# A change to a kernel

A Trainium2 kernel in Tile for eight cores. Each change is traced through the code before it is run; then its result is given, and at the end why.

## The inputs

From the reference program:

~~~python
D_MODEL = 1024
BATCH = 1
SEQ = 2048
DEPTH = 1
CHUNK = 64
BAND_PREV = 8
BAND = (BAND_PREV + 1) * CHUNK
REL_CLIP = 256
N_REL = REL_CLIP + CHUNK
W_A = D_MODEL // 2
HEAD_A = 64
H_A = W_A // HEAD_A
W_B = D_MODEL // 2
HEAD_B = 64
H_B = W_B // HEAD_B
DECAY_LORA = 64
A_LORA = 64
GATE_LORA = 128
D_FF = 4 * D_MODEL
ATT_COLS = 3 * W_A
RWKV_COLS = 3 * W_B + DECAY_LORA + A_LORA + GATE_LORA
GATE_COLS = 2 * D_MODEL
IN_COLS = ATT_COLS + RWKV_COLS + GATE_COLS
RMS_EPS = 1e-6
GN_EPS = HEAD_B * 1e-5
NEG_INF = -1e30
kernel_name = "chunked_attn_rwkv7_gated_hybrid"
_drawn_inputs = setup_float32
def setup_float32(seed: int = 0) -> dict:
    key = jax.random.key(0)
    ks = jax.random.split(key, 24)
    L = DEPTH
    def nrm(k, shape, scale):
        return jax.random.normal(k, shape, jnp.float32) * scale
    return {
        "x": nrm(ks[0], (BATCH, SEQ, D_MODEL), 1.0),
        "pre_mix_g": 1.0 + nrm(ks[1], (L, D_MODEL), 0.05),
        "w_in": nrm(ks[2], (L, D_MODEL, IN_COLS), D_MODEL ** -0.5),
        "gate_bias": nrm(ks[3], (L, GATE_COLS), 0.1),
        "rel_bias": nrm(ks[4], (L, H_A, N_REL), 0.5),
        "shift_mu": jax.random.uniform(ks[5], (L, RWKV_COLS), jnp.float32),
        "w0": jax.random.uniform(ks[6], (L, W_B), jnp.float32, -5.0, 0.5),
        "w2": nrm(ks[7], (L, DECAY_LORA, W_B), 0.1),
        "a0": nrm(ks[8], (L, W_B), 0.1),
        "a2": nrm(ks[9], (L, A_LORA, W_B), A_LORA ** -0.5),
        "g2": nrm(ks[10], (L, GATE_LORA, W_B), GATE_LORA ** -0.5),
        "k_k": 0.85 + nrm(ks[11], (L, W_B), 0.05),
        "k_a": 1.0 + nrm(ks[12], (L, W_B), 0.05),
        "r_k": nrm(ks[13], (L, H_B, HEAD_B), 0.1),
        "ln_x_w": 1.0 + nrm(ks[14], (L, W_B), 0.05),
        "ln_x_b": nrm(ks[15], (L, W_B), 0.05),
        "proj_a": nrm(ks[16], (L, W_A, D_MODEL), W_A ** -0.5),
        "proj_b": nrm(ks[17], (L, W_B, D_MODEL), W_B ** -0.5),
        "w_out": nrm(ks[18], (L, D_MODEL, D_MODEL), D_MODEL ** -0.5),
        "post_mix_g": 1.0 + nrm(ks[19], (L, D_MODEL), 0.05),
        "pre_ffn_g": 1.0 + nrm(ks[20], (L, D_MODEL), 0.05),
        "w_up": nrm(ks[21], (L, D_MODEL, D_FF), D_MODEL ** -0.5),
        "w_down": nrm(ks[22], (L, D_FF, D_MODEL), D_FF ** -0.5),
        "post_ffn_g": 1.0 + nrm(ks[23], (L, D_MODEL), 0.05),
    }
def setup_float32(seed=0):
    import zlib
    import numpy as np
    out = dict(_drawn_inputs(seed))
    spreads = {}
    factors = {}
    for name, (base, spread) in spreads.items():
        noise = np.random.default_rng([zlib.crc32(name.encode()), seed]).standard_normal(out[name].shape)
        drawn = base * np.exp(spread * noise) if base else spread * noise
        out[name] = __import__('jax').numpy.asarray(drawn.astype(out[name].dtype))
    for name, factor in factors.items():
        out[name] = (out[name] * factor).astype(out[name].dtype)
    return out
def setup_inputs():
    return {k: jnp.asarray(v).astype(jnp.bfloat16) for k, v in setup_float32(0).items()}
~~~

## The kernel

This version passes the check below. Parts that the changes do not touch are left out, as marked.

~~~python
from contextlib import ExitStack
import ml_dtypes
import numpy as np
import concourse.bass as bass
import concourse.tile as tile
from concourse import mybir
from concourse.replica_groups import PhysicalAddress, get_dma_mask_from_physical, logical_to_physical_core_id
BF = mybir.dt.bfloat16
F32 = mybir.dt.float32
ACT = mybir.ActivationFunctionType
ALU = mybir.AluOpType
AX = mybir.AxisListType
RG = [list(range(8))]
# ... lines 14 to 17 left out
def _tables():
# ... lines 19 to 24 left out
    for b in (1, 2, 4, 8, 16, 32):
        s, t = i[:, None], i[None, :]
        m = ((s // (2 * b) == t // (2 * b)) & (s % (2 * b) < b) & (t % (2 * b) >= b)).astype(np.float32)
        lv.append(m if b == 1 else m.T[:, i % (2 * b) < b])
# ... lines 29 to 41 left out
    off, cols = {}, []
    o = 0
    for k, v in parts.items():
        off[k] = (o, v.shape[1])
        o += v.shape[1]
        cols.append(v)
    return off, np.concatenate(cols, 1).astype(np.float32)
# ... lines 49 to 56 left out
def kernel(tc, ins, outs):
    nc = tc.nc
    V, S, G, T, SY = nc.vector, nc.scalar, nc.gpsimd, nc.tensor, nc.sync
    ctx = ExitStack()
    with ctx:
        pid = SY.partition_id()
        vpid = V.partition_id()
        pers = ctx.enter_context(tc.sbuf_pool(name="pers", bufs=1))
        stp = ctx.enter_context(tc.sbuf_pool(name="stp", bufs=4))
        wp = ctx.enter_context(tc.sbuf_pool(name="wp", bufs=6))
        off, tabv = _tables()
        ntab = tabv.shape[1]
# ... lines 69 to 72 left out
        gpost = pers.tile([128, 2, 1024], BF, name="gpost")
# ... lines 74 to 77 left out
        def pmm(nm, dt=F32, cols=512):
            return ps.tile([128, cols], dt, name=nm, tag="mm", bufs=2)
        def prw(nm, dt=F32, cols=512):
            return ps.tile([128, cols], dt, name=nm, tag="rw", bufs=3)
        def b2(nm, shape=(128, 4, 256), dt=BF):
            return wk.tile(list(shape), dt, name=nm, tag="b2", bufs=11)
# ... lines 84 to 86 left out
        for t in range(2):
            SY.dma_start(out=xt[:, t, :], in_=x_d[0, bass.ds(pid * 256 + t * 128, 128), :])
        SY.dma_start(out=xprev[:], in_=x_d[0, bass.ds((pid * 256 + 2047) % 2048, 1), :])
        ctab = pers.tile([128, 16], F32, name="ctab")
        SY.dma_start(out=ctab[:], in_=core_d[bass.ds(pid, 1), :].to_broadcast([128, 16]))
        identt = pers.tile([128, 128], BF, name="ident")
        S.dma_start(out=identt[:], in_=tab_d[:, 0:128])
        ident = identt[:]
        gst = pers.tile([22, 128], BF, name="gst")
        S.dma_start(out=gst[0:8, :], in_=ins["pre_mix_g"][:].flatten().rearrange("(r p) -> r p", p=128))
        S.dma_start(out=gst[8:22, :], in_=ins["shift_mu"][:].flatten().rearrange("(r p) -> r p", p=128))
        r8 = b2("r8", (8, 320))
        S.dma_start(out=r8[:], in_=ins["rel_bias"][0])
# ... lines 100 to 102 left out
        G.memset(mhalf[:], -0.5)
        ones = pers.tile([128, 128], F32, name="ones")
        G.memset(ones[:], 1.0)
# ... lines 106 to 122 left out
        def load_next():
# ... lines 124 to 128 left out
            a, b = src.shape[1], src.shape[2]
            W[nm] = w[:, 0:a * b].rearrange("p (a b) -> p a b", a=a)
            SY.dma_start(out=W[nm], in_=src)
# ... lines 132 to 134 left out
        for nm, n in (("w0", 4), ("a0", 4), ("k_k", 4), ("k_a", 4), ("gate_bias", 16),
# ... lines 136 to 139 left out
            G.dma_start(out=vst[o:o + n, :], in_=src)
# ... lines 141 to 143 left out
        G.dma_start(out=vst2[:], in_=ins["pre_ffn_g"][:].flatten().rearrange("(r p) -> r p", p=128))
# ... lines 145 to 147 left out
        V.tensor_copy(out=grev[:, 0:384], in_=r8[:, 319:320].to_broadcast([8, 384]))
        V.tensor_copy(out=grev[:, 383:703], in_=r8[:, ::-1])
        V.tensor_copy(out=grev[:, 703:768], in_=r8[:, 0:1].to_broadcast([8, 65]))
        g_d = nc.dram_tensor("g_dram", [8, 768], BF)
        lw = b2("lw", (128, 2, 512))
        SY.dma_start(out=g_d[:, :], in_=grev[:])
        SY.dma_start(out=lw[0:64, 0, :], in_=ins["w2"][0])
        SY.dma_start(out=lw[64:128, 0, :], in_=ins["a2"][0])
        SY.dma_start(out=lw[:, 1, :], in_=ins["g2"][0])
        load_next()
        SY.dma_start(out=tab[:], in_=tab_d[:, :])
# ... lines 159 to 161 left out
        SY.dma_start(out=bias[:], in_=bass.AP(g_d, 0, [[1, 128], [768, 8], [1, 640]]))
# ... lines 163 to 174 left out
        V.tensor_copy(out=vec1[:], in_=gps[:, 0:22])
# ... lines 176 to 188 left out
        V.tensor_scalar(out=omu, in0=smu, scalar1=-1.0, scalar2=1.0, op0=ALU.mult, op1=ALU.add)
        def late_vectors():
# ... lines 191 to 195 left out
            V.tensor_scalar(out=ohka, in0=vv("k_a"), scalar1=-0.5, scalar2=1.0, op0=ALU.mult, op1=ALU.add)
# ... lines 197 to 199 left out
        def rms_part(msq, n, epsv):
            ms = stp.tile([128, 1], F32, name="ms")
            G.tensor_scalar(out=ms[0:n], in0=msq, scalar1=epsv, scalar2=None, op0=ALU.add)
            return ms
        def rms_rstd(dst, msq, n, epsv):
            ms = rms_part(msq, n, epsv)
            G.tensor_tensor(out=dst, in0=ms[0:n], in1=mhalf[0:n, 0:1], op=ALU.pow)
        def rsqrt_dve(x, n, fill=()):
            t = stp.tile([128, n], mybir.dt.int32, name="rq_t", tag=f"rqt{n}", bufs=2)
            V.tensor_scalar(out=t[:], in0=x.bitcast(mybir.dt.int32), scalar1=1, scalar2=None, op0=ALU.logical_shift_right)
            y = stp.tile([128, n], mybir.dt.int32, name="rq_y", tag=f"rqy{n}", bufs=2)
            V.tensor_scalar(out=y[:], in0=t[:], scalar1=-1.0, scalar2=float(0x5F3759DF), op0=ALU.mult, op1=ALU.add)
            yf, a = y[:].bitcast(F32), t[:].bitcast(F32)
            fill = list(fill)
            for _ in range(2):
# ... lines 215 to 220 left out
                V.scalar_tensor_tensor(out=yf, in0=a, scalar=1.5, in1=yf, op0=ALU.add, op1=ALU.mult)
# ... lines 222 to 228 left out
        def head_rsqrt(hs, scale, add, floor, fill=()):
            xs = stp.tile([128, 16], F32, name="hsx", bufs=2)
            if floor is not None:
                V.tensor_scalar(out=xs[:], in0=hs[:, 0:16], scalar1=floor, scalar2=None, op0=ALU.max)
            else:
                V.tensor_scalar(out=xs[:], in0=hs[:, 0:16], scalar1=scale, scalar2=add, op0=ALU.mult, op1=ALU.add)
            y = rsqrt_dve(xs[:], 16, fill)
            yb_ = stp.tile([128, 16], BF, name="hsy", bufs=2)
            V.tensor_copy(out=yb_[:], in_=y)
            return yb_
        def head_rows(yb_, nm, sign):
            tp_ = prw(nm + "_t", BF, 1024)
            T.transpose(tp_[0:16, 0:128], yb_[:], ident)
            r16 = stp.tile([16, 128], BF, name="hsr", bufs=2)
            S.activation(out=r16[:], in_=tp_[0:16, 0:128], func=ACT.Copy, scale=sign)
# ... lines 244 to 249 left out
        ss = [stp.tile([128, 1], F32, name="ss") for _ in range(2)]
        rs = [stp.tile([128, 1], F32, name="rs") for _ in range(2)]
        ssp = stp.tile([128, 1], F32, name="ssp")
        rp = stp.tile([128, 1], F32, name="rp")
        rpb = stp.tile([128, 1], BF, name="rpb")
        S.activation(out=junk[:], in_=xt[:, 0, :], func=ACT.Square, scale=1.0 / 32, accum_out=ss[0][:])
        V.tensor_tensor_reduce(out=junk2[:], in0=xt[:, 1, :], in1=xt[:, 1, :], scale=1.0 / 1024, scalar=0.0,
                               op0=ALU.mult, op1=ALU.add, accum_out=ss[1][:])
        S.activation(out=junk[0:1, :], in_=xprev[:], func=ACT.Square, scale=1.0 / 32, accum_out=ssp[0:1])
        xns = []
        for t in range(2):
            rms_rstd(rs[t][:], ss[t][:], 128, 1e-6)
            xn = b2("xn", (128, 1024))
            V.tensor_scalar(out=xn[:], in0=xt[:, t, :], scalar1=rs[t][:], scalar2=None, op0=ALU.mult)
            xns.append(xn)
        rms_rstd(rp[0:1], ssp[0:1], 1, 1e-6)
        G.tensor_tensor(out=rpb[0:1], in0=rp[0:1], in1=ctab[0:1, 0:1], op=ALU.mult)
        warm_up(10)
        for t in range(2):
# ... lines 269 to 274 left out
            for kt in range(5, 8):
                S.activation(out=hT[:, kt, 1 + t * 128:129 + t * 128], in_=pt2[:, kt * 128:(kt + 1) * 128], func=ACT.Copy, scale=gpre[:, kt:kt + 1])
# ... lines 277 to 281 left out
        for kt in range(8):
            T.matmul(pp[:, kt:kt + 1], lhsT=xprev[0:1, kt * 128:(kt + 1) * 128], rhs=rpb[0:1, :], start=True, stop=True)
        V.tensor_tensor(out=hT[:, :, 0:1], in0=pp[:, 0:8].unsqueeze(2), in1=gpre.unsqueeze(2), op=ALU.mult)
        def proj_tile(w, ci, dst, m):
# ... lines 286 to 289 left out
            S.activation(out=tmp[:], in_=p[:, 0:256], func=ACT.Copy, scale=smu[:, m:m + 1])
            V.scalar_tensor_tensor(out=dst, in0=p[:, 1:257], scalar=omu[:, m:m + 1], in1=tmp[:], op0=ALU.mult, op1=ALU.add)
# ... lines 292 to 301 left out
        S.activation(out=cwa[0:64, :], in_=cwa[0:64, :], func=ACT.Tanh)
        S.activation(out=cg[:], in_=cg[:], func=ACT.Tanh, scale=0.5)
        V.tensor_scalar(out=cg[:], in0=cg[:], scalar1=0.5, scalar2=0.5, op0=ALU.mult, op1=ALU.add)
# ... lines 305 to 308 left out
        G.memset(cs[:, :, 0:1], 0.0)
        qz = wk.tile([128, 4, 2, 256], BF, name="qz")
        sA = b2("sA")
        def decay_half(p2):
# ... lines 313 to 318 left out
            for q in range(2):
                p = p2 * 2 + q
                th = wk.tile([128, 256], F32, name="th", bufs=2)
                S.activation(out=th[:], in_=zw[:, q * 256:(q + 1) * 256], func=ACT.Tanh, scale=0.5, bias=hw0[:, p:p + 1])
                S.activation(out=sA[:, p, :], in_=za[:, q * 256:(q + 1) * 256], func=ACT.Tanh, scale=0.5, bias=ha0[:, p:p + 1])
                for c in range(2):
                    V.tensor_tensor_scan(out=cs[:, p * 2 + c, 1:129], data0=ones[:], data1=th[:, c * 128:(c + 1) * 128],
                                         initial=0.0, op0=ALU.add, op1=ALU.add)
                G.tensor_scalar(out=k2[:, p, :], in0=sA[:, p, :], scalar1=hka[:, p:p + 1], scalar2=ohka[:, p:p + 1], op0=ALU.mult, op1=ALU.add)
        for p in range(4):
            proj_tile(W["k"], p, kT[:, p, :], 4 + p)
            V.tensor_scalar(out=kkr[:, p, :], in0=kT[:, p, :], scalar1=vv("k_k", p), scalar2=None, op0=ALU.mult)
            if p:
                S.activation(out=sq[:, p - 1, :], in_=kkr[:, p - 1, :], func=ACT.Square)
# ... lines 333 to 335 left out
        S.activation(out=sq[:, 3, :], in_=kkr[:, 3, :], func=ACT.Square)
# ... lines 337 to 354 left out
        V.tensor_copy(out=cme[:].rearrange("p c a -> p a c"), in_=cs[:, :, 64:129:64])
        V.tensor_tensor(out=cs[:], in0=cs[:], in1=cme[:, 0, :].unsqueeze(2).to_broadcast([128, 8, 129]), op=ALU.subtract)
        ER = wk.tile([128, 8, 130], BF, name="ER")
        S.activation(out=ER[:, :, 0:129], in_=cs[:], func=ACT.Exp, scale=-0.5 * DC)
        EK = b2("EK", (128, 8, 128))
        S.activation(out=EK[:], in_=cs[:, :, 1:129], func=ACT.Exp, scale=0.5 * DC)
        elme = wk.tile([128, 2, 8], F32, name="elme")
        S.activation(out=elme[:], in_=cme[:], func=ACT.Exp, scale=-0.5 * DC)
        elm, elc = elme[:, 0, :], elme[:, 1, :]
        inv = head_rsqrt(hs_sq, None, None, 1e-24, fill=[
            lambda: V.tensor_tensor(out=k2[:], in0=k2[:], in1=kT[:], op=ALU.mult),
            lambda: V.tensor_scalar(out=sA[:], in0=sA[:], scalar1=-0.5, scalar2=-0.5, op0=ALU.mult, op1=ALU.add)])
        pv0 = value_mm(0)
        S.activation(out=kv_mine[:, 1024:1536], in_=pv0[:], func=ACT.Copy)
        pv1 = value_mm(1)
        S.activation(out=kv_mine[:, 1536:2048], in_=pv1[:], func=ACT.Copy)
# ... lines 371 to 384 left out
        V.tensor_tensor(out=AR[:, :, 0, :], in0=v8(kkn), in1=ER[:, :, 0:128], op=ALU.mult)
        V.tensor_tensor(out=bb[:], in0=kkn[:], in1=sA[:], op=ALU.mult)
        proj_tile(W["r"], 2, rT[:, 2, :], 2)
        V.tensor_tensor(out=Bc[:], in0=v8(bb), in1=EK[:], op=ALU.mult)
        proj_tile(W["r"], 3, rT[:, 3, :], 3)
        V.tensor_tensor(out=Kc[:], in0=v8(k2), in1=EK[:], op=ALU.mult)
        V.tensor_tensor(out=AR[:, :, 1, :], in0=v8(rT), in1=ER[:, :, 1:129], op=ALU.mult)
        def bias_mask(i):
            qt, h = divmod(i, 8)
            bm = wk.tile([128, 640], BF, name="bm", bufs=4)
            G.tensor_tensor(out=bm[:].rearrange("p (a k) -> p a k", a=5), in0=bias[:, h, :].rearrange("p (a k) -> p a k", a=5),
                            in1=ctab[:, 1 + qt * 5:6 + qt * 5].unsqueeze(2).to_broadcast([128, 5, 128]), op=ALU.add)
            return bm
        kv_all = nc.dram_tensor("kv_all", [8, 128, 2048], BF)
        with tc.collective(replica_groups=RG, shared_outs=[kv_all[:, :, :]], sems=1) as cc:
            (recv,) = cc.sems
            inc = cc.remote_dma_broadcast_einops(kv_all[:, :, :], kv_mine[:], remote_sem=recv, repeat="R p f -> S R p f")
            cc.wait_inc(recv, inc, acquire=[kv_all[:, :, :]])
        prevkv = wk.tile([128, 2, 2048], BF, name="prevkv")
        G.memset(qz[0:64, :, 1, :], 0.0)
        G.memset(qz[64:128, :, 0, :], 0.0)
        for s in range(2):
            SY.dma_start(out=prevkv[:, s, :], in_=kv_all[bass.ds((pid + 6 + s) % 8, 1), :, :].rearrange("r p f -> p (r f)"))
# ... lines 408 to 415 left out
        G.tensor_tensor(out=Au[:], in0=AR[:, :, 0, :], in1=elm_b, op=ALU.mult)
        G.memset(bias[64:128, :, 576:640], NEG)
        G.memset(bias[0:64, :, 0:64], NEG)
        vT = b2("vT")
        Aall = wk.tile([128, 16, 512], BF, name="Aall")
        def amat(pc):
            pa = [prw("pA"), prw("pA")]
            for e in range(2):
                es = slice(64 * e, 64 * e + 64)
                T.matmul(pa[e][:, 0:256], lhsT=Bc[es, pc, :], rhs=AR[es, pc, :, :].rearrange("p a t -> p (a t)"), start=True, stop=True)
                T.matmul(pa[e][:, 256:512], lhsT=Kc[es, pc, :], rhs=AR[es, pc, :, :].rearrange("p a t -> p (a t)"), start=True, stop=True)
            for e in range(2):
                if e == 1:
                    S.activation(out=Aall[:, pc * 2 + e, :], in_=pa[e][:], func=ACT.Copy)
                    (G if pc < 7 else V).tensor_tensor(out=Aall[:, pc * 2 + e, :], in0=Aall[:, pc * 2 + e, :], in1=tb("mask4"), op=ALU.mult)
                else:
                    V.tensor_tensor(out=Aall[:, pc * 2 + e, :], in0=pa[e][:], in1=tb("mask4"), op=ALU.mult)
        def qproj(p):
# ... lines 434 to 436 left out
            for e in range(2):
                es = slice(64 * e, 64 * e + 64)
                S.activation(out=qz[es, p, e, :].rearrange("p (t q) -> p t q", t=2)[:, :, ::-1],
                             in_=pj[es, 0:256].rearrange("p (t q) -> p t q", t=2), func=ACT.Copy, scale=0.125)
        gq = list(range(16))
        gcur = []
        def half_gate():
# ... lines 444 to 447 left out
            if not gcur:
                gcur.append(pmm("pg"))
# ... lines 450 to 459 left out
            S.activation(out=gate[:, gi, :], in_=pj[:, 0:256], func=ACT.Tanh, scale=0.5, bias=hgb[:, gi:gi + 1])
# ... lines 461 to 490 left out
        def bonus_rk():
            for p in range(4):
                G.tensor_scalar(out=bon[:, p, :], in0=rT[:, p, :], scalar1=vv("r_k", p), scalar2=None, op0=ALU.mult)
            G.tensor_tensor(out=bon[:], in0=bon[:], in1=k2[:], op=ALU.mult)
# ... lines 495 to 501 left out
        def out_scales():
            for p in range(4):
                G.tensor_scalar(out=wg[:, p, :], in0=gT[:, p, :], scalar1=vv("ln_x_w", p), scalar2=None, op0=ALU.mult)
                G.tensor_scalar(out=bv[:, p, :], in0=bv[:, p, :], scalar1=vv("ln_x_b", p), scalar2=None, op0=ALU.add)
            G.tensor_tensor(out=bv[:], in0=bv[:], in1=gT[:], op=ALU.mult)
# ... lines 507 to 514 left out
        def att_scores(i):
# ... lines 516 to 531 left out
            V.tensor_tensor_reduce(out=sb[:], in0=sc[:, 0:640], in1=bms.pop(i)[:], scale=-1.0, scalar=3.0e38,
                                   op0=ALU.add, op1=ALU.min, accum_out=nm[:])
# ... lines 534 to 536 left out
        def att_exp(i):
# ... lines 538 to 542 left out
            S.activation(out=P[:], in_=sb[:], func=ACT.Exp, scale=-1.0, bias=nm[:], accum_out=rsum[:, i % 2:i % 2 + 1])
# ... lines 544 to 611 left out
        def inv_init(g):
# ... lines 613 to 615 left out
            V.tensor_tensor(out=U[:], in0=M[:], in1=idb, op=ALU.add)
# ... lines 617 to 654 left out
        def inv_T(l, g):
# ... lines 656 to 660 left out
            V.tensor_tensor(out=halves(Tt, b, 0), in0=pT_[:, 0:256].rearrange("p (n b) -> p n b", b=b), in1=halves(Tt, b, 0), op=ALU.add)
# ... lines 662 to 690 left out
        G.tensor_tensor(out=Bh[:], in0=Bc[:], in1=ere_b, op=ALU.mult)
        bms.update({i: bias_mask(i) for i in range(2, 4)})
        G.tensor_tensor(out=Kh[:], in0=Kc[:], in1=ere_b, op=ALU.mult)
# ... lines 694 to 717 left out
        def sum_mn(p):
            TX = TXs[p]
            mp = prw("mp")
            for c in range(2):
                for e in range(2):
                    j = c * 2 + e
                    es = slice(64 * e, 64 * e + 64)
# ... lines 725 to 738 left out
        G.tensor_tensor(out=Dg[:], in0=tb("dstack").unsqueeze(1).to_broadcast([128, 8, 64]),
# ... lines 740 to 743 left out
        for n, (l, g) in enumerate(slots):
# ... lines 745 to 747 left out
            if n == 13:
                SY.dma_start(out=gpost[:, 0, :], in_=ins["post_mix_g"][0:1, :].to_broadcast([128, 1024]))
                SY.dma_start(out=gpost[:, 1, :], in_=ins["post_ffn_g"][0:1, :].to_broadcast([128, 1024]))
                G.tensor_tensor(out=Ru[:], in0=AR[:, :, 1, :], in1=elm_b, op=ALU.mult)
# ... lines 752 to 785 left out
        for p in range(4):
            for e in range(2):
                es = slice(64 * e, 64 * e + 64)
# ... lines 789 to 791 left out
        S.activation(out=mn_mine[:, :, 0:64], in_=cpv[:, :, 0:64], func=ACT.Copy)
        V.tensor_tensor(out=mn_mine[:, :, 64:128], in0=cpv[:, :, 64:128], in1=MN[:, :, 1, 64:128], op=ALU.add)
        mn_all = W["mn"][:].rearrange("p (r f) -> p r f", r=8)
        mnm = mn_mine[:].rearrange("p a b -> p (a b)")
        with tc.collective(replica_groups=RG, shared_outs=[mn_all], sems=1) as cc:
            (recv,) = cc.sems
            inc = cc.remote_dma_broadcast_einops(mn_all, mnm, remote_sem=recv, repeat="R p f -> S p R f")
            cc.wait_inc(recv, inc, acquire=[mn_all])
        Yc = wk.tile([128, 8, 128], F32, name="Yc", tag="f4", bufs=1)
        out_scales()
        def queries(p):
            TX = TXs[p]
            qp = prw("qp")
            for c in range(2):
                for e in range(2):
                    u = (p * 2 + c) * 2 + e
                    j = c * 2 + e
                    es = slice(64 * e, 64 * e + 64)
# ... lines 810 to 812 left out
            V.tensor_tensor(out=QT[:, 2 * p:2 * p + 2, :], in0=qp[:, 0:256].rearrange("p (c t) -> p c t", c=2),
                            in1=Ru[:, 2 * p:2 * p + 2, :], op=ALU.add)
            V.tensor_copy(out=Yc[:, 2 * p:2 * p + 2, :], in_=qp[:, 256:512].rearrange("p (c t) -> p c t", c=2))
        G.tensor_scalar(out=gate[:, 0:8, :], in0=gate[:, 0:8, :], scalar1=1.0, scalar2=None, op0=ALU.add)
# ... lines 817 to 840 left out
        def merge_a_out(m):
            pc_ = b2("pAs", (128, 2, 256))
            S.activation(out=pc_[:], in_=pas[m].rearrange("p (m t) -> p m t", m=2), func=ACT.Copy)
            G.tensor_tensor(out=mA[:, m:m + 2, :], in0=gate[:, m:m + 2, :], in1=pc_[:], op=ALU.mult)
        mnv = mn_all.rearrange("p r (a b) -> p r a b", a=4)
        S.activation(out=Sall[:, 1, :].rearrange("p (a i) -> p a i", a=4), in_=mnv[:, 0, :, 64:128], func=ACT.Copy)
        for r in range(1, 7):
            so = Sall[:, r + 1, :].rearrange("p (a i) -> p a i", a=4)
            sp = prw("sp")
            for p in range(4):
                for e in range(2):
                    es = slice(64 * e, 64 * e + 64)
                    T.matmul(sp[es, p * 64:(p + 1) * 64], lhsT=mnv[es, r, p, 0:64],
                             rhs=mnv[es, 0, p, 64:128] if r == 1 else Sall[es, r, p * 64:(p + 1) * 64], start=True, stop=True)
            V.tensor_tensor(out=so, in0=sp[:, 0:256].rearrange("p (a i) -> p a i", a=4), in1=mnv[:, r, :, 64:128], op=ALU.add)
# ... lines 856 to 870 left out
        V.tensor_copy(out=So[:, 0, :], in_=Sall[:, bass.ds(vpid, 1), :].rearrange("p r f -> p (r f)"))
        merge_a(1)
        merge_a(2)
        sp = prw("s1")
        for p in range(4):
            for e in range(2):
                es = slice(64 * e, 64 * e + 64)
                T.matmul(sp[es, p * 64:(p + 1) * 64], lhsT=MN[es, p, 0, 0:64], rhs=So[es, 0, p * 64:(p + 1) * 64], start=True, stop=True)
        V.tensor_tensor(out=So[:, 1, :].rearrange("p (a i) -> p a i", a=4), in0=sp[:, 0:256].rearrange("p (a i) -> p a i", a=4),
                        in1=MN[:, :, 0, 64:128], op=ALU.add)
        merge_a(3)
        yT = b2("yT")
        for p2 in range(2):
            yp = prw("yp")
            for q in range(2):
                p = p2 * 2 + q
                for c in range(2):
                    for e in range(2):
                        es = slice(64 * e, 64 * e + 64)
                        T.matmul(yp[es, q * 256 + c * 128:q * 256 + (c + 1) * 128], lhsT=So[es, c, p * 64:(p + 1) * 64],
                                 rhs=QT[es, 2 * p + c, :], start=True, stop=True)
            V.tensor_tensor(out=yT[:, p2 * 2:p2 * 2 + 2, :].rearrange("p a t -> p (a t)"), in0=yp[:],
                            in1=Yc[:, 4 * p2:4 * p2 + 4, :].rearrange("p a t -> p (a t)"), op=ALU.add)
        merge_a_out(0)
        merge_a_out(2)
        yc = b2("yc")
        ysq = b2("ysq")
        cens = []
        for p2 in range(2):
            cp = prw("cen")
            for q in range(2):
                T.matmul(cp[:, q * 256:(q + 1) * 256], lhsT=tb("cmat"), rhs=yT[:, p2 * 2 + q, :], start=True, stop=True)
            cpv = cp[:].rearrange("p (a t) -> p a t", a=2)
            S.activation(out=ysq[:, p2 * 2:p2 * 2 + 2, :], in_=cpv, func=ACT.Square)
            cens.append(cpv)
        def gn_weight(p2):
            V.tensor_tensor(out=yc[:, p2 * 2:p2 * 2 + 2, :], in0=cens[p2], in1=wg[:, p2 * 2:p2 * 2 + 2, :], op=ALU.mult)
        gn_weight(0)
        merge_a(4)
        hs_gn = head_sums(ysq, "gn")
        rst = head_rsqrt(hs_gn, 1.0 / 64, 64e-5, None)
        gn_weight(1)
        merge_a(5)
        merge_a(6)
        merge_a(7)
        merge_a_out(4)
        rst16 = head_rows(rst, "gn", 1.0)
        merge_a_out(6)
        for c in range(2):
            ib = prw("gnb")
            cs_ = slice(c * 128, (c + 1) * 128)
            for p in range(4):
                T.matmul(ib[:, p * 128:(p + 1) * 128], lhsT=tb("selt")[0:16, (2 * p + c) * 128:(2 * p + c + 1) * 128], rhs=rst16[:], start=True, stop=True)
            V.tensor_tensor(out=yc[:, :, cs_], in0=yc[:, :, cs_], in1=ib[:].rearrange("p (a t) -> p a t", a=4), op=ALU.mult)
            V.tensor_tensor(out=ybT[c][:], in0=yc[:, :, cs_], in1=bv[:, :, cs_], op=ALU.add)
        mT = [pers.tile([128, 8, 128], BF, name=f"mT{t}") for t in range(2)]
        def merge_b(t, m0, n, pool, pj):
            ts = slice(t * 128, (t + 1) * 128)
            for m in range(m0, m0 + n):
                for kt in range(4):
                    T.matmul(pj[:, (m - m0) * 128:(m - m0 + 1) * 128], lhsT=W["pb"][:, kt, m * 128:(m + 1) * 128], rhs=ybT[t][:, kt, :], start=kt == 0, stop=kt == 3)
            mB = pool.tile([128, n, 128], BF, name="mB", bufs=2 if n == 2 else 1)
            V.scalar_tensor_tensor(out=mB[:], in0=gate[:, 8 + m0:8 + m0 + n, ts], scalar=1.0,
                                   in1=pj[:, 0:n * 128].rearrange("p (m t) -> p m t", m=n), op0=ALU.add, op1=ALU.mult)
            V.tensor_tensor(out=mT[t][:, m0:m0 + n, :], in0=mB[:], in1=mA[:, m0:m0 + n, ts], op=ALU.add)
        for m in range(0, 8, 2):
            merge_b(0, m, 2, wk, pmm("pB_"))
        order.__exit__(None, None, None)
        ctx2.close()
        fk = ctx.enter_context(tc.sbuf_pool(name="fk", bufs=1, reuse_waits="tile"))
        fs = ctx.enter_context(tc.psum_pool(name="fs", bufs=1, reuse_waits="tile"))
        load_next()
        wd = [fk.tile([128, 4, 1024], BF, name=f"w_d{i}") for i in range(6)]
        wsrc.append(("d6", wd_d[:, 24:28, :]))
        wsrc.append(("d7", wd_d[:, 28:32, :]))
        def load_down(i):
            SY.dma_start(out=wd[i][:], in_=wd_d[:, 4 * i:4 * i + 4, :])
        x1 = fk.tile([128, 2, 1024], F32, name="x1")
        hfT = fk.tile([128, 8, 256], BF, name="hfT")
        gff = vec[:, 44:52]
# ... lines 951 to 957 stand in the diff
            z = fs.tile([128, 512], F32, name="z", tag="acc", bufs=4)
            for kt in range(8):
                T.matmul(z[:], lhsT=mT[t][:, kt, :],
                         rhs=W[f"o{kt // 4}"][:, kt % 4, n * 512:(n + 1) * 512], start=kt == 0, stop=kt == 7)
            return z, half_stats(z[:], n, 1.0 / 32)
        def z_weight(z, n):
            zt = fk.tile([128, 512], F32, name="zt", bufs=3)
            V.tensor_tensor(out=zt[:], in0=z[:], in1=gpost[:, 0, n * 512:(n + 1) * 512], op=ALU.mult)
            return zt
        def z_norm(t, zg, mz, ssz):
            rs = stp.tile([128, 1], F32, name="rsz")
            rms_rstd(rs[:], ssz[:], 128, mz[:])
            ssh = []
            for n in range(2):
                ns = slice(n * 512, (n + 1) * 512)
                V.scalar_tensor_tensor(out=x1[:, t, ns], in0=zg[n][:], scalar=rs[:], in1=xt[:, t, ns], op0=ALU.mult, op1=ALU.add)
                ssh.append(half_stats(x1[:, t, ns], n, 1.0 / 32))
            rs2 = stp.tile([128, 1], F32, name="rsh")
            mh = rms_part(ssh[0][:], 128, 1e-6)
            rms_rstd(rs2[:], ssh[1][:], 128, mh[:])
            hf = fk.tile([128, 1024], BF, name="hf", bufs=2)
            V.tensor_scalar(out=hf[:, 0:512], in0=x1[:, t, 0:512], scalar1=rs2[:], scalar2=None, op0=ALU.mult)
            S.activation(out=hf[:, 512:1024], in_=x1[:, t, 512:1024], func=ACT.Copy, scale=rs2[:])
            hfs.append(hf)
        def z_transpose(t):
            hf = hfs[t]
            pt = fs.tile([128, 1024], BF, name="hfp", tag="tr", bufs=1)
            pt2 = fs.tile([128, 1024], BF, name="hfq", tag="up", bufs=3)
            ts = slice(t * 128, (t + 1) * 128)
            for kt in range(8):
                T.transpose((pt if kt < 5 else pt2)[:, kt * 128:(kt + 1) * 128], hf[:, kt * 128:(kt + 1) * 128], ident)
            for kt in range(5, 8):
                S.activation(out=hfT[:, kt, ts], in_=pt2[:, kt * 128:(kt + 1) * 128], func=ACT.Copy, scale=gff[:, kt:kt + 1])
            V.tensor_tensor(out=hfT[:, 0:5, ts], in0=pt[:, 0:640].rearrange("p (k t) -> p k t", k=5),
                            in1=gff[:, 0:5].unsqueeze(2).to_broadcast([128, 5, 128]), op=ALU.mult)
        def z_first(t):
            z, ss = z_tile(t, 0)
            return z_weight(z, 0), rms_part(ss[:], 128, 4e-6)
        order = tc.manual_schedule(engines={mybir.EngineType.DVE, mybir.EngineType.PE})
        order.__enter__()
        zg00, mz0 = z_first(0)
        z01, ss0 = z_tile(0, 1)
        for m in range(0, 8, 4):
            merge_b(1, m, 4, fk, fs.tile([128, 512], F32, name="pB2", tag="up", bufs=3))
        zg01 = z_weight(z01, 1)
        z_norm(0, (zg00, zg01), mz0, ss0)
        zg10, mz1 = z_first(1)
        z11, ss1 = z_tile(1, 1)
        z_transpose(0)
        zg11 = z_weight(z11, 1)
        z_norm(1, (zg10, zg11), mz1, ss1)
        order.__exit__(None, None, None)
        for _ in range(3):
            load_next()
        uT = fk.tile([128, 32, 256], BF, name="uT")
        def up_out(up, dst):
            ur = fk.tile([128, 512], BF, name="ur", bufs=3)
            S.activation(out=ur[:], in_=up[:], func=ACT.Relu)
            uv = ur[:].rearrange("p (a t) -> p a t", a=dst.shape[1])
            V.tensor_tensor(out=dst, in0=uv, in1=uv, op=ALU.mult)
        NT = 3
        for t in range(2):
            if t:
                z_transpose(1)
            ts = slice(t * 128, (t + 1) * 128)
            for uc in range(NT):
                up = fs.tile([128, 512], F32, name="up", tag="up", bufs=3)
                for m in range(4):
                    for kt in range(8):
                        T.matmul(up[:, m * 128:(m + 1) * 128], lhsT=W[f"u{uc}"][:, kt, m * 128:(m + 1) * 128], rhs=hfT[:, kt, ts], start=kt == 0, stop=kt == 7)
                up_out(up, uT[:, uc * 4:uc * 4 + 4, ts])
        load_down(0)
        load_next()
        load_next()
        for i in range(1, 6):
            load_down(i)
        load_next()
        load_next()
        wd += [W["d6"], W["d7"]]
        for uc in range(NT, 8):
            for m2 in range(2):
                up = fs.tile([128, 512], F32, name="up", tag="up", bufs=3)
                for q in range(2):
                    m = m2 * 2 + q
# ... lines 1042 to 1094 stand in the diff
~~~

## The check

Each version is built for the chip and then run in the instruction-level simulator with its race detector on. The run must end, and the outputs must be finite and agree with the reference within bounds. A version can fail by a data race, a semaphore race, a deadlock, NaN or inf, wrong values, a read of memory that it has not written, or a refusal by the build. The simulator fills memory that was never written with NaN and refuses most reads of bytes that still belong to an earlier tile. Tile gives a tile its slot at its first write; tiles of one tag take their slots in the order in which the code first writes them, while other ready work may be reordered; a deadlock over slots is found when the kernel is built.

## Change 1, to the kernel above

~~~diff
--- before.py
+++ after.py
@@ -951,7 +951,7 @@
         def half_stats(z, n, scale):
             ss = stp.tile([128, 1], F32, name="ssz")
             jk = fk.tile([128, 512], BF, name="jk", bufs=2)
-            S.activation(out=jk[:], in_=z, func=ACT.Square, scale=scale, accum_out=ss[:])
+            S.activation(out=jk[:, 0:z.shape[1]], in_=z, func=ACT.Square, scale=scale, accum_out=ss[:])
             return ss
         hfs = []
         def z_tile(t, n):
@@ -1042,53 +1042,52 @@
                     for kt in range(8):
                         T.matmul(up[:, q * 256:(q + 1) * 256], lhsT=W[f"u{uc}"][:, kt, m * 128:(m + 1) * 128], rhs=hfT[:, kt, :], start=kt == 0, stop=kt == 7)
                 up_out(up, uT[:, uc * 4 + m2 * 2:uc * 4 + m2 * 2 + 2, :])
-        g1 = [fk.tile([128, 7, 512], BF, name=f"g_out1{n}") for n in range(2)]
-        for g_ in g1:
-            G.memset(g_[:], 0.0)
+        pieces = [[(n * 512, (n + 1) * 512) for n in range(2)], [(n * 256, (n + 1) * 256) for n in range(4)]]
+        gots = [[fk.tile([128, 7, b - a], BF, name=f"g_out{t}{n}") for n, (a, b) in enumerate(pieces[t])] for t in range(2)]
+        for g_ in gots[0] + gots[1]:
+            m = g_.shape[1] * g_.shape[2] // 256
+            G.tensor_copy(out=g_[:].rearrange("p r f -> p (r f)"), in_=uT[:, 10:10 + m, :].rearrange("p a t -> p (a t)"))
         out_v = outs[0][0].rearrange("(r t p) d -> t p r d", r=8, t=2)
-        for t in range(2):
-            ssz, zg = [], []
-            for n in range(2):
-                ns = slice(n * 512, (n + 1) * 512)
-                z = fs.tile([128, 512], F32, name="z", tag="acc", bufs=4)
-                for kt in range(32):
-                    T.matmul(z[:], lhsT=uT[:, kt, t * 128:(t + 1) * 128],
-                             rhs=wd[kt // 4][:, kt % 4, ns], start=kt == 0, stop=kt == 31)
-                ssz.append(half_stats(z[:], n, 1.0 / 32))
-                zt = fk.tile([128, 512], F32, name="zt", bufs=3)
-                V.tensor_tensor(out=zt[:], in0=z[:], in1=gpost[:, 1, ns], op=ALU.mult)
-                zg.append(zt)
-            rs = stp.tile([128, 1], F32, name="rsu")
-            mz = rms_part(ssz[0][:], 128, 1e-6)
-            rms_rstd(rs[:], ssz[1][:], 128, mz[:])
-            yos = []
-            for n in range(2):
-                ns = slice(n * 512, (n + 1) * 512)
-                yo = fk.tile([128, 512], BF, name="yo", bufs=4)
-                V.scalar_tensor_tensor(out=yo[:], in0=zg[n][:], scalar=rs[:], in1=x1[:, t, ns], op0=ALU.mult, op1=ALU.add)
-                yos.append(yo)
-                if t == 0:
-                    g_o = fk.tile([128, 8, 512], BF, name=f"g_out{t}{n}")
-                    with tc.collective(replica_groups=RG, shared_outs=[g_o[:]], sems=1) as cc:
-                        (recv,) = cc.sems
-                        inc = cc.remote_dma_broadcast_einops(g_o[:], yo[:], remote_sem=recv, repeat="R p f -> S p R f")
-                        cc.wait_inc(recv, inc, acquire=[g_o[:]])
-                    SY.dma_start(out=out_v[t][:, :, ns], in_=g_o[:])
-                else:
-                    S.dma_start(out=out_v[t][:, 0, ns], in_=yo[:])
-        with tc.collective(replica_groups=RG, shared_outs=[g[:] for g in g1], sems=2) as cc:
+        def send_out(cc, t, yos):
+            got = gots[t]
             for arm in tc.SwitchCoreId([mybir.EngineType.Pool], n=128):
                 rank = arm.logical % 8
                 phys = [logical_to_physical_core_id(arm.logical - rank + r, 0) for r in range(8)]
                 root = PhysicalAddress.from_phys(phys[0], node_id=0)
                 masks = [get_dma_mask_from_physical(p_, phys[0]) for p_ in phys]
                 if rank == 0:
-                    cc.wait_entry_barrier(synchronizes=[g1[0][:]])
-                for n in range(2):
+                    cc.wait_entry_barrier(synchronizes=[got[0][:]])
+                for n, yo in enumerate(yos):
                     if rank == 0:
-                        cc.wait_inc(cc.sems[n], sum(bin(k).count("1") for k in masks[1:]), acquire=[g1[n][:]])
+                        cc.wait_inc(cc.sems[n], sum(bin(k).count("1") for k in masks[1:]), acquire=[got[n][:]])
                     else:
-                        cc.remote_dma(g1[n][:, rank - 1, :], yos[n][:], remote_sem=cc.sems[n],
+                        cc.remote_dma(got[n][:, rank - 1, :], yo[:], remote_sem=cc.sems[n],
                                       pid=root.pnc, routing_id=root.rid, dma_engine_mask=masks[rank])
-        for n in range(2):
-            SY.dma_start(out=out_v[1][:, 1:8, n * 512:(n + 1) * 512], in_=g1[n][:])
+        for t in range(2):
+            with tc.collective(replica_groups=RG, shared_outs=[g[:] for g in gots[t]], sems=len(gots[t])) as cc:
+                cols = [(0, 512), (512, 1024)] if t == 0 else [(0, 512), (512, 768), (768, 1024)]
+                sumsq, zg = None, []
+                for a, b in cols:
+                    z = fs.tile([128, 512], F32, name="z", tag="acc", bufs=4)
+                    for kt in range(32):
+                        T.matmul(z[:, 0:b - a], lhsT=uT[:, kt, t * 128:(t + 1) * 128],
+                                 rhs=wd[kt // 4][:, kt % 4, a:b], start=kt == 0, stop=kt == 31)
+                    ssz = half_stats(z[:, 0:b - a], 0, 1.0 / 32)
+                    if b < 1024:
+                        sumsq = rms_part(ssz[:], 128, sumsq[:] if a else 1e-6)
+                    zt = fk.tile([128, 512], F32, name="zt", bufs=3)
+                    V.tensor_tensor(out=zt[:, 0:b - a], in0=z[:, 0:b - a], in1=gpost[:, 1, a:b], op=ALU.mult)
+                    zg.append(zt)
+                rs = stp.tile([128, 1], F32, name="rsu")
+                rms_rstd(rs[:], ssz[:], 128, sumsq[:])
+                yos = []
+                for a, b in pieces[t]:
+                    k = max(k_ for k_ in range(len(cols)) if cols[k_][0] <= a)
+                    o = a - cols[k][0]
+                    yo = fk.tile([128, b - a], BF, name=f"yo{t}", bufs=len(pieces[t]))
+                    V.scalar_tensor_tensor(out=yo[:], in0=zg[k][:, o:o + b - a], scalar=rs[:], in1=x1[:, t, a:b], op0=ALU.mult, op1=ALU.add)
+                    yos.append(yo)
+                    S.dma_start(out=out_v[t][:, 0, a:b], in_=yo[:])
+                send_out(cc, t, yos)
+            for n, (a, b) in enumerate(pieces[t]):
+                SY.dma_start(out=out_v[t][:, 1:8, a:b], in_=gots[t][n][:])
~~~

### Trace

1. The diff in order.
 - `half_stats`: the discarded square goes to `jk[:, 0:z.shape[1]]`.
 - `g1` and its memsets go. `gots[0]` is two tiles [128,7,512] and `gots[1]` four tiles [128,7,256], prefilled by `G.tensor_copy` from `uT[:, 10:10+m, :]`.
 - The two t=0 broadcast collectives and the `g_o` [128,8,512] tiles go. `send_out` performs the gather to rank 0 for either t.
 - `tc.collective` now opens before the down matmuls of each t, with 2 then 4 semaphores.
 - t=1 uses column groups of 512, 256 and 256 and output pieces of 4 x 256. `yo` splits into tags `yo0` (2 slots) and `yo1` (4 slots).
 - Core-local stores go on the scalar queue; the gathered rows go out on `SY`.

2. `half_stats`. Older callers pass `z[:]` and `x1[:, t, ns]`, both [128,512], so `jk` is written whole. New callers pass `z[:, 0:b - a]`, 512 or 256 wide. Input and output widths agree on every trip, and nothing reads `jk`. The `n` argument is unused in the printed body, so passing 0 changes nothing.

3. Prefill shapes. For width 512, m = 7*512//256 = 14, so the source is `uT[:, 10:24, :]`, 3584 elements, equal to the flattened tile. For width 256, m = 7 gives 1792, also equal. Is `uT` written there? Chunks 0 to 11 come from uc 0..2 over both t halves, and 12 to 31 from `range(NT, 8)`. Chunks 10 to 23 therefore have writers earlier in the code. Both operands are bf16 SBUF, legal for GpSimd; the PSUM prohibition is not touched.

4. Space in the changed area, per partition. Removed: two g1 tiles of 7168 B, two `g_o` of 8192 B and four `yo` of 1024 B, total 34816 B. Added: two of 7168, four of 3584, two yo0 of 1024 and four yo1 of 512, total 32768 B. The demand falls by 2048 B.

5. PSUM. Five `z` tiles use tag `acc` with 4 slots. The fifth (t=1, columns 768..1024) needs the slot of the first, whose readers are the Square and the multiply by `gpost`, neither depending on later tiles. Each z is one 2 KiB bank and holds one group, `start=kt == 0` to `stop=kt == 31`, so no second group clears its bits. The right half of a 256-wide z is never written; is it read? Statistics, multiply and output all stop at `b - a`.

6. RMS arithmetic. For t=0, `sumsq` = ss(0..512) + 1e-6, and the last group's `ssz` enters `rms_rstd` with `sumsq[:]` as the added scalar. For t=1, group 1 gives ss + 1e-6; group 2 (512..768, a nonzero, b < 1024) adds `sumsq[:]`; group 3 has b = 1024 and enters `rms_rstd`. Scale 1/32 squares to 1/1024, so the three add up to the mean square plus epsilon. The power uses `mhalf` = -0.5. Correct for both.

7. Small slots. `ms` has 4: t=0 takes two, t=1 three. The third of t=1 reuses an older slot, whose reader runs before the t=0 outputs. `ssz` has 4, each read at once by a Pool add. `zt` has 3: t=1's second and third take slots of t=0's tiles, freed by t=0's `yo` instructions. Those need only t=0 statistics, so no cycle forms. All three t=1 `zt` can be live together.

8. Piece mapping. t=0: k = 0, 1 with o = 0. t=1: piece 0 has k=0, o=0; piece 256 has k=0, o=256; piece 512 has k=1, o=0; piece 768 has k=2, o=0. Each slice lies within the written part of its `zt`. `yo` slots cover all pieces, so no send or store source is overwritten later.

9. Gather addressing. Rank r writes `got[n][:, rank - 1, :]`, indices 0 to 6, and `out_v[t][:, 1:8, a:b]` stores those as r = 1..7. Row r=0 comes from the local `yo`. The t=0 rows get the same split as t=1. Other ranks store prefilled bytes in r=1..7 of their own outputs. Does that fail? Before the edit those ranks stored memset zeros for half the tokens in the same way and the version passed, so those copies cannot be compared against the reference. The new filler is finite.

10. Semaphores. t=0 has `cc.sems[0..1]` for two pieces, t=1 `cc.sems[0..3]` for four. Each piece has its own semaphore, and its wait is the sum of set bits of `masks[1:]`, one mask per sender. Does the narrower transfer post fewer increments? The count is formed from the engine mask, not from bytes, and the sender is given that same mask. Different pieces cannot meet one another's wait.

11. Could a remote write land before the prefill on rank 0? `shared_outs=[g[:] for g in gots[t]]` names every tile, and the collective opens after the copies in the code. `wait_entry_barrier(synchronizes=[got[0][:]])` names only the first tile, yet each later wait has `acquire=[got[n][:]]` before its `SY` read. The implementation of the entry signal is not shown; the declaration covers all four tiles.

12. Is there a cycle now that compute sits inside the collective? Rank 0's Pool waits in t=0's arm for seven senders. Those need rank 0's t=0 entry and their own t=0 `yo`, both earlier than any t=1 work. Afterwards Pool computes t=1's rstd. The senders' t=1 arm needs rank 0's second entry, which depends on prefills and on Pool getting past the first arm. All cores keep the order t=0, t=1. The removed broadcasts take away their receive waits together with their `g_o` readers, so no read is left without a wait.

13. DRAM stores. The scalar queue writes r=0 and `SY` writes r=1..7, for disjoint column pieces and separate t. No two stores overlap, so unordered completion is harmless.

14. Weighing. No certain fault was found. The riskiest new access is the seven remote writes into `gots[1][n]` over the prefilled bytes; `shared_outs=[g[:] for g in gots[t]]` and the per-piece `wait_inc(..., acquire=[got[n][:]])` close it. What remains is whether the builder accepts ordinary compute inside an open collective, on which the printed lines show no obstacle. The forecast is a pass.

Verdict before the run: it passes the check (chance of passing: 79 in 100).

### Result

The version failed with a semaphore race.

~~~text
concourse.bass_interp.WorkerRaceCondition: Worker process crashed during simulation: 2 (exit code 1), 3 (exit code 1), 4 (exit code 1), 7 (exit code 1), 8 (exit code 1)
Worker 2 raised bass_rust.SemaphoreRace: core 3 (I-3419) increments semaphore 255:monotonic_255 from 50 to 52 and is ordered neither after Pool (I-3156)'s wait for it >= 48 nor after core 1 (I-3054) (incremented it to 34), core 2 (I-3054) (incremented it to 36), core 7 (I-3054) (incremented it to 38), core 3 (I-3054) (incremented it to 40), core 6 (I-3054) (incremented it to 42), core 0 (I-3054) (incremented it to 44), core 4 (I-3054) (incremented it to 46), core 5 (I-3054) (incremented it to 48), which that wait counted: on hardware it may land first and be what that wait saw instead.
(The other workers' errors are in this exception's `raised`, and on stderr.)
~~~

## Trying a fix

Semaphore 255 gains 2 from each of eight cores per collective, which fits the entry signals. Those before kv_all and mn_all make 32; the eight I-3054 increments, 34 to 48, are the t=0 gather's. Core 3's I-3419 (50 to 52) is then likely its t=1 signal, and Pool I-3156 a peer's t=0 entry wait. A broadcast brings every core data from all peers. In `send_out` only rank 0 receives, so nothing a peer sends core 3 orders its next signal after that peer's wait or the landings it counted. The changed line is `with tc.collective(...)` under `for t in range(2)`: it puts another collective behind a gather. The old gather came last. One collective around both halves removes the second signal; a further broadcast would only add traffic to order it.

~~~diff
--- before.py
+++ after.py
@@ -1056,14 +1056,14 @@
                 root = PhysicalAddress.from_phys(phys[0], node_id=0)
                 masks = [get_dma_mask_from_physical(p_, phys[0]) for p_ in phys]
-                if rank == 0:
+                if rank == 0 and t == 0:
                     cc.wait_entry_barrier(synchronizes=[got[0][:]])
                 for n, yo in enumerate(yos):
                     if rank == 0:
-                        cc.wait_inc(cc.sems[n], sum(bin(k).count("1") for k in masks[1:]), acquire=[got[n][:]])
+                        cc.wait_inc(cc.sems[2 * t + n], sum(bin(k).count("1") for k in masks[1:]), acquire=[got[n][:]])
                     else:
-                        cc.remote_dma(got[n][:, rank - 1, :], yo[:], remote_sem=cc.sems[n],
+                        cc.remote_dma(got[n][:, rank - 1, :], yo[:], remote_sem=cc.sems[2 * t + n],
                                       pid=root.pnc, routing_id=root.rid, dma_engine_mask=masks[rank])
-        for t in range(2):
-            with tc.collective(replica_groups=RG, shared_outs=[g[:] for g in gots[t]], sems=len(gots[t])) as cc:
+        with tc.collective(replica_groups=RG, shared_outs=[g[:] for g in gots[0] + gots[1]], sems=6) as cc:
+            for t in range(2):
                 cols = [(0, 512), (512, 1024)] if t == 0 else [(0, 512), (512, 768), (768, 1024)]
                 sumsq, zg = None, []
@@ -1090,4 +1090,5 @@
                     S.dma_start(out=out_v[t][:, 0, a:b], in_=yo[:])
                 send_out(cc, t, yos)
+        for t in range(2):
             for n, (a, b) in enumerate(pieces[t]):
                 SY.dma_start(out=out_v[t][:, 1:8, a:b], in_=gots[t][n][:])
~~~

The last collective now has one entry round, ending at 48, and no signal follows it. All six buffers are prefilled before it opens. Slots 0 and 1 serve t=0, slots 2 to 5 serve t=1, so no count is shared, and tile space does not change. The new risks are six semaphores in one collective and a second switch in which rank 0 repeats no entry wait; the builder may object to either. A pass is more likely than not. Chance of passing: 77 in 100.

The patched version passed the check.

The pass confirms that the race goes once t=0 and t=1 share one collective; the patched version was not run on a chip. It bears out the reading of the second entry signal, though the exact owner of I-3156 stays inferred. The patch cures the fault and keeps both gathers. It gives up a separate entry round for t=1, and the t=0 `SY` stores now stand after the t=1 work in the code.

## Why change 1 failed

The deciding rule comes from the tools' source: an increment that a wait did not count is safe if it is ordered after that wait, or after the increments which the wait counted. The gather's senders had neither order. Before the change the gather was the last collective, so no later entry signal could follow its wait.

The message says hardware may be misled. Yet if each core's t=1 signal follows its own t=0 entry wait (likely, not printed), the first such signal comes after all eight t=0 signals, so rank 0 had already signalled with its prefill done, and an early pass would overwrite nothing live. On that reading no harm on a chip is shown, and only the checker objects.

The trace in hindsight. Step 12 went wrong. It noted that senders need "rank 0's second entry", yet never asked what orders one sender's second entry signal after another sender's first entry wait. It named only rank 0's entry as what the senders need, while the wait in the message counts the signals of all eight cores. It also said "Rank 0's Pool waits in t=0's arm for seven senders"; `cc.wait_inc` only declares a count and holds no engine in that arm. Its remark that the removed broadcasts lose their waits "together with their `g_o` readers" looked only at reads, and not at the order that data pushed by every core can give.

Step 10 examined only `cc.sems[n]` and so missed the entry counter. Step 11 met the entry signal and set it aside, considering only the bytes. Step 14 then named compute inside an open collective as all that remained in doubt, and so left the second entry round out of its weighing; the patched version keeps that compute inside and passes.

The printed code showed the pattern: the passing kernel ran its single gather after all printed broadcasts, with no collective behind it, while the change puts `with tc.collective` inside `for t in range(2)`. The byte sums of step 4, the shapes of step 3 and the RMS arithmetic of step 6 hold.

To carry over. When a change puts another collective after a gather to one core, check what orders each core's next entry signal after every other core's previous entry wait, or after the increments which that wait counted; a gather returns nothing to its senders that could do so.
